# A change to a kernel

A Trainium2 kernel in Tile for eight cores. Each change is traced through the code before it is run; then its result is given, and at the end why.

## The inputs

From the reference program:

~~~python
D_MODEL = 2048
BATCH = 1
SEQ = 512
DEPTH = 1
CHUNK = 64
Q_BLOCK = 128
HEAD_DIM = 64
N_HEADS_DIFF = D_MODEL // (4 * HEAD_DIM)
N_HEADS_SB = D_MODEL // (4 * HEAD_DIM)
N_HEADS_CH = D_MODEL // (4 * HEAD_DIM)
DIFF_WIDTH = N_HEADS_DIFF * 2 * HEAD_DIM
SB_WIDTH = N_HEADS_SB * HEAD_DIM
CH_WIDTH = N_HEADS_CH * HEAD_DIM
MIX_WIDTH = DIFF_WIDTH + SB_WIDTH + CH_WIDTH
QKV_WIDTH = 3 * MIX_WIDTH
LEFT_CHUNKS = 8
BAND = (LEFT_CHUNKS + 1) * CHUNK
MAX_REL = 128
N_REL = (CHUNK - 1) + MAX_REL + 1
D_FF = 5632
CONV_WIDTH = 3
NORM_EPS = 1e-6
SUBLN_EPS = 1e-5
kernel_name = 'hybrid_chunk_causal_diff_sb_band_encoder'
_drawn_inputs = setup_float32
def setup_float32(seed: int = 0) -> dict:
    key = jax.random.key(0)
    ks = jax.random.split(key, 20)
    def nrm(k, shape, scale):
        return jax.random.normal(k, shape, jnp.float32) * scale
    def gain(k, shape):
        return 1.0 + nrm(k, shape, 0.05)
    return {
        'x': nrm(ks[0], (BATCH, SEQ, D_MODEL), 1.0),
        'attn_norm': gain(ks[1], (DEPTH, D_MODEL)),
        'w_qkv': nrm(ks[2], (DEPTH, D_MODEL, QKV_WIDTH), D_MODEL ** -0.5),
        'lambda_q1': nrm(ks[3], (DEPTH, HEAD_DIM), 0.1),
        'lambda_k1': nrm(ks[4], (DEPTH, HEAD_DIM), 0.1),
        'lambda_q2': nrm(ks[5], (DEPTH, HEAD_DIM), 0.1),
        'lambda_k2': nrm(ks[6], (DEPTH, HEAD_DIM), 0.1),
        'diff_subln': gain(ks[7], (DEPTH, 2 * HEAD_DIM)),
        'sb_norm': gain(ks[8], (DEPTH, N_HEADS_SB, HEAD_DIM)),
        'rel_bias': nrm(ks[9], (DEPTH, N_HEADS_CH, N_REL), 0.2),
        'ch_norm': gain(ks[10], (DEPTH, N_HEADS_CH, HEAD_DIM)),
        'w_o': nrm(ks[11], (DEPTH, MIX_WIDTH, D_MODEL), MIX_WIDTH ** -0.5),
        'ffn_norm': gain(ks[12], (DEPTH, D_MODEL)),
        'w_gate': nrm(ks[13], (DEPTH, D_MODEL, D_FF), D_MODEL ** -0.5),
        'w_up': nrm(ks[14], (DEPTH, D_MODEL, D_FF), D_MODEL ** -0.5),
        'conv_w': nrm(ks[15], (DEPTH, CONV_WIDTH, D_FF), CONV_WIDTH ** -0.5),
        'conv_b': nrm(ks[16], (DEPTH, D_FF), 0.02),
        'w_down': nrm(ks[17], (DEPTH, D_FF, D_MODEL), D_FF ** -0.5),
        'final_norm': gain(ks[18], (D_MODEL,)),
    }
def setup_float32(seed=0):
    import zlib
    import numpy as np
    out = dict(_drawn_inputs(seed))
    spreads = {}
    factors = {'lambda_q1': 4.379,
     'lambda_k1': 3.175,
     'lambda_q2': 64.0,
     'sb_norm': 2.939,
     'ch_norm': 2.73,
     'conv_b': 6.856,
     'diff_subln': 4.242,
     'ffn_norm': 3.115}
    for name, (base, spread) in spreads.items():
        noise = np.random.default_rng([zlib.crc32(name.encode()), seed]).standard_normal(out[name].shape)
        drawn = base * np.exp(spread * noise) if base else spread * noise
        out[name] = jnp.asarray(drawn.astype(out[name].dtype))
    for name, factor in factors.items():
        out[name] = (out[name] * factor).astype(out[name].dtype)
    return out
def setup_inputs():
    return {k: jnp.asarray(v).astype(jnp.bfloat16) for k, v in setup_float32(0).items()}
~~~

## The kernel

This version passes the check below.

~~~python
import numpy as np
import concourse.bass as bass
from concourse import mybir
BF = mybir.dt.bfloat16
F32 = mybir.dt.float32
ACT = mybir.ActivationFunctionType
ALU = mybir.AluOpType
AX = mybir.AxisListType
GROUPS = [list(range(8))]
CORES = ("core_a", "core_b", "hbm")
NEG = -30000.0
def input_shard_spec():
    return {
        "w_o": (None, None, CORES),
        "w_gate": (None, None, CORES),
        "w_up": (None, None, CORES),
        "w_down": (None, None, CORES),
        "conv_w": (None, None, CORES),
        "conv_b": (None, CORES),
        "sb_norm": (None, CORES, None),
        "ch_norm": (None, CORES, None),
        "rel_bias": (None, CORES, None),
        "ffn_norm": (None, CORES),
        "final_norm": (CORES,),
    }
def _alibi_table():
    p = np.arange(128)[:, None]
    j = np.arange(512)[None, :]
    dist = np.abs(p - j + 384).astype(np.float32)
    tab = np.stack([-(2.0 ** (-(h + 1))) * dist for h in range(8)]).astype(np.float32)
    mask = (j - 384) // 64 > p // 64
    tab = np.where(mask[None], np.float32(NEG), tab)
    return tab.reshape(8 * 128, 512)
class Timeline:
    def __init__(self):
        self.busy = []
    def reserve(self, at, dur):
        pos = 0
        for n, (b, e) in enumerate(self.busy):
            if at + dur <= b:
                pos = n
                break
            at = max(at, e)
        else:
            pos = len(self.busy)
        self.busy.insert(pos, (at, at + dur))
        return at + dur
def interleave(chains, banks, start, hop=0.2):
    now, free, events = start, banks, {}
    engines = {e: Timeline() for e in "VAP"}
    live = [[g, start, next(g)] for g in chains]
    while live:
        moved = True
        while moved:
            moved = False
            for c in list(live):
                while c[2] is not None and c[2][0] != "burst":
                    kind, arg = c[2][0], c[2][1]
                    if kind == "wait":
                        if arg not in events:
                            break
                        c[1] = max(c[1], events[arg])
                    elif kind == "take":
                        spare = c[2][3] if len(c[2]) > 2 and c[2][2] not in events else 0
                        if free < arg + spare or c[1] > now:
                            break
                        free -= arg
                        c[1] = now
                    elif kind == "give":
                        free += arg
                    elif kind == "set":
                        events[arg] = c[1] + (c[2][2] if len(c[2]) > 2 else 0.0)
                    elif kind == "at":
                        c[1] = max(c[1], arg)
                    elif kind == "ops":
                        last = None
                        for e, d in arg:
                            c[1] = engines[e].reserve(c[1] + (hop if e != last else 0.0), d)
                            last = e
                        c[1] += hop
                    c[2] = next(c[0], None)
                    moved = True
                if c[2] is None:
                    live.remove(c)
        if not live:
            break
        ready = [c for c in live if c[2][0] == "burst"]
        c = next((c for c in ready if c[1] <= now), None)
        if c is None:
            later = [c[1] for c in live if c[2][0] == "burst" or c[2][0] == "take" and c[1] > now]
            assert later, [c[2] for c in live]
            now = min(later)
            continue
        now = max(now, c[1]) + c[2][1]
        c[1] = now
        c[2] = next(c[0], None)
        if c[2] is None:
            live.remove(c)
def kernel(tc, ins, outs):
    nc = tc.nc
    PE, DVE, SC, PL, SP = nc.tensor, nc.vector, nc.scalar, nc.gpsimd, nc.sync
    out = outs[0][0]
    x = ins["x"][0]
    alibi_dram = nc.inline_tensor(_alibi_table(), name="alibi_table")
    relrow_dram = nc.dram_tensor("relrow_scratch", [1, 640], BF)
    SC.preload_act_table_set("natural_log_exp_and_others")
    P = tc.sbuf_pool(name="persist", bufs=1)
    pp = P.__enter__()
    psA_cm = tc.psum_pool(name="ps", bufs=1)
    ps = psA_cm.__enter__()
    def bank(shape, dt=F32, name="pb"):
        return ps.tile(shape, dt, tag="bank", bufs=8, name=name)
    wo = pp.tile([128, 16, 256], BF, name="wo")
    wgu = pp.tile([128, 16, 1408], BF, name="wgu")
    wd = pp.tile([128, 8, 5, 256], BF, name="wd")
    wd6 = pp.tile([128, 4, 256], BF, name="wd6")
    ygd = [pp.tile([128, 8, 256], BF, name=f"ygd{h}") for h in range(2)]
    ygs = [pp.tile([128, 8, 256], BF, name=f"ygs{h}") for h in range(2)]
    xg = [[pp.tile([128, 8, 256], BF, name=f"xg{h}_0"), pp.tile([128, 8, 130], F32, name=f"xg{h}_1")] for h in range(2)]
    x1T = pp.tile([128, 2, 512], BF, name="x1T")
    xsend = [[pp.tile([128, 256], BF, name=f"xsend{h}_0"), pp.tile([128, 130], F32, name=f"xsend{h}_1")] for h in range(2)]
    ph1_cm = tc.sbuf_pool(name="ph1", bufs=1)
    p1 = ph1_cm.__enter__()
    w1 = p1.tile([128, 16, 2, 3, 64], BF, name="w1")
    w2 = p1.tile([128, 16, 3, 128], BF, name="w2")
    wd_flat = wd[:].rearrange("p r t d -> p (r t d)")
    x0 = p1.tile([128, 2, 2048], BF, name="x0")
    xs = [x0[:], wd_flat[:, 0:4096].rearrange("p (b d) -> p b d", b=2)]
    hT = [p1.tile([128, 16, 256], BF, name=f"hT{h}") for h in range(2)]
    xcol = p1.tile([128, 4, 256], BF, name="xcol")
    ones_f = pp.tile([128, 128], F32, name="ones_f")
    DVE.memset(ones_f[:], 1.0)
    ones_b = pp.tile([128, 128], BF, name="ones_b")
    DVE.memset(ones_b[:], 1.0)
    ident = pp.tile([128, 128], BF, name="ident")
    PL.affine_select(out=ident[:], in_=ones_f[:], pattern=[[-1, 128]], compare_op=ALU.is_equal, fill=0.0, base=0, channel_multiplier=1)
    anti = pp.tile([128, 128], BF, name="anti")
    PL.affine_select(out=anti[:], in_=ones_f[:], pattern=[[1, 128]], compare_op=ALU.is_equal, fill=0.0, base=-127, channel_multiplier=1)
    anti96 = pp.tile([96, 96], BF, name="anti96")
    PL.affine_select(out=anti96[:], in_=ones_f[0:96, 0:96], pattern=[[1, 96]], compare_op=ALU.is_equal, fill=0.0, base=-95, channel_multiplier=1)
    nones = pp.tile([128, 128], BF, name="nones")
    DVE.memset(nones[:], -1.0)
    negU = pp.tile([128, 128], BF, name="negU")
    PL.affine_select(out=negU[:], in_=nones[:], pattern=[[-1, 128]], compare_op=ALU.is_ge, fill=0.0, base=0, channel_multiplier=1)
    ones_d = pp.tile([128, 128], BF, name="ones_d")
    DVE.memset(ones_d[:], 1.0 / 128)
    ones_s = pp.tile([128, 128], BF, name="ones_s")
    DVE.memset(ones_s[:], 0.0)
    DVE.memset(ones_s[0:64, 0:64], 1.0 / 64)
    DVE.memset(ones_s[64:128, 64:128], 1.0 / 64)
    onec = pp.tile([128, 1], BF, name="onec")
    DVE.memset(onec[:], 1.0)
    nhalf = pp.tile([128, 2], F32, name="nhalf")
    DVE.memset(nhalf[:], -0.5)
    eps6 = pp.tile([128, 1], F32, name="eps6")
    DVE.memset(eps6[:], 1e-6)
    eps2k = pp.tile([128, 1], F32, name="eps2k")
    DVE.memset(eps2k[:], 2048e-6)
    eps5 = pp.tile([128, 1], F32, name="eps5")
    DVE.memset(eps5[:], 1e-5)
    relrow = pp.tile([1, 640], BF, name="relrow")
    DVE.memset(relrow[:], 1.0)
    def load_x(h, c, n=512):
        SP.dma_start(
            out=xs[h][:, :, c * n:(c + 1) * n],
            in_=x[h * 256:(h + 1) * 256, c * n:(c + 1) * n].rearrange("(b p) d -> p b d", p=128),
        )
    wq = ins["w_qkv"][0]
    wq1 = wq[:, 3072:6144].rearrange("(k p) (s c) -> p k s c", p=128, c=512)
    wq2 = wq[:, 0:3072].rearrange("(k p) (s c) -> p k s c", p=128, c=1024)
    def load_w1(c):
        for k in range(4 * c, 4 * c + 4):
            SP.dma_start(out=w1[:, k].rearrange("p t s c -> p (t s) c"), in_=wq1[:, k, :, bass.ds(pid * 64, 64)])
    def load_w2(c):
        for k in range(4 * c, 4 * c + 4):
            SP.dma_start(out=w2[:, k], in_=wq2[:, k, :, bass.ds(pid * 128, 128)])
    lamv = pp.tile([128, 4, 64], BF, name="lamv")
    alibi = pp.tile([128, 512], BF, name="alibi")
    prow = pp.tile([6, 128], BF, name="prow")
    DVE.memset(prow[:], 0.0)
    prow2 = pp.tile([24, 128], BF, name="prow2")
    DVE.memset(prow2[:], 0.0)
    gfin = pp.tile([128, 256], BF, name="gfin")
    grow = pp.tile([16, 128], BF, name="grow")
    relb = pp.tile([2, 96], BF, name="relb")
    load_x(0, 0, 256)
    load_x(0, 1, 256)
    load_x(0, 1)
    SP.dma_start(out=grow[:], in_=ins["attn_norm"][0].rearrange("(k p) -> k p", p=128))
    load_x(0, 2)
    SP.dma_start(out=relb[:], in_=ins["rel_bias"][0, 0].rearrange("(a p) -> a p", p=96))
    load_x(0, 3)
    load_x(1, 0)
    pid = SP.partition_id()
    for c in range(4):
        load_w1(c)
    load_x(1, 1)
    for c in range(4):
        load_w2(c)
    load_x(1, 2)
    load_x(1, 3)
    gcol_f = pp.tile([128, 16], F32, name="gcol_f")
    def gains():
        gcol_p = bank([128, 16], BF, name="gcol_p")
        PE.transpose(gcol_p[:], grow[:], ident[0:16, 0:16])
        DVE.tensor_copy(gcol_f[:], gcol_p[:])
    def cw(j, t, m):
        c = 6 + 5 * j + t if t < 5 else 26 + j
        return prm[0:m, c:c + 1]
    prm = pp.tile([128, 32], F32, name="prm")
    neglam = pp.tile([128, 1], F32, name="neglam")
    gy_f = pp.tile([128, 2], F32, name="gy_f")
    gffn_f = pp.tile([128, 2], F32, name="gffn_f")
    gfin_f = pp.tile([128, 256], F32, name="gfin_f")
    def lambda_column(after):
        lam2 = pp.tile([128, 2, 64], F32, name="lam2")
        d = DVE.tensor_tensor(lam2[:], lamv[:, 0:4:2, :], lamv[:, 1:4:2, :], ALU.mult)
        tc.add_manual_dep(d.ins, after.ins.name, mybir.DependencyInfo(mybir.DependencyClass.Sync, mybir.DependencyReason.DATA), reason="order")
        lams = pp.tile([128, 2], F32, name="lams")
        DVE.tensor_reduce(lams[:], lam2[:], AX.X, ALU.add)
        lame = pp.tile([128, 2], F32, name="lame")
        SC.activation(lame[:], lams[:], ACT.Exp)
        DVE.tensor_tensor(neglam[:], lame[:, 1:2], lame[:, 0:1], ALU.subtract)
        DVE.tensor_scalar(neglam[:], neglam[:], -0.2, None, ALU.add)
    def load_parameters():
        SC.dma_start(out=prow[2:3, :], in_=ins["diff_subln"][0:1, :])
        SC.dma_start(out=prow[3:4, 0:64], in_=ins["sb_norm"][0, 0:1, :])
        SC.dma_start(out=prow[3:4, 64:128], in_=ins["ch_norm"][0, 0:1, :])
        SC.dma_start(out=prow[4:6, :], in_=ins["ffn_norm"][0].rearrange("(a p) -> a p", p=128))
        for i, n in enumerate(("lambda_q1", "lambda_k1", "lambda_q2", "lambda_k2")):
            PL.dma_start(out=lamv[:, i, :], in_=ins[n][0:1, :].broadcast_to([128, 64]))
    def load_conv():
        for j in range(4):
            cv = ins["conv_w"][0, j, :] if j < 3 else ins["conv_b"][0, :]
            SP.dma_start(out=prow2[5 * j:5 * j + 5, :], in_=cv[0:640].rearrange("(t p) -> t p", p=128))
        SP.dma_start(out=prow2[20:23, 0:64], in_=ins["conv_w"][0, :, 640:704])
        SP.dma_start(out=prow2[23:24, 0:64], in_=ins["conv_b"][0:1, 640:704])
        SP.dma_start(out=gfin[:], in_=ins["final_norm"].rearrange("(o d) -> o d", o=1).broadcast_to([128, 256]))
    def parameters():
        prm_p = bank([128, 8], BF, name="prm_p")
        PE.transpose(prm_p[:, 0:6], prow[:], ident[0:6, 0:6])
        DVE.tensor_copy(prm[:, 0:6], prm_p[:, 0:6])
        DVE.tensor_scalar(gy_f[:, 0:1], prm[:, 2:3], 0.8, None, ALU.mult)
        DVE.tensor_copy(gy_f[:, 1:2], prm[:, 3:4])
        DVE.tensor_scalar(gffn_f[:], prm[:, 4:6], 2048.0 ** 0.5, None, ALU.mult)
    def conv_parameters():
        cv_p = bank([128, 24], BF, name="cv_p")
        PE.transpose(cv_p[:], prow2[:], ident[0:24, 0:24])
        DVE.tensor_copy(prm[:, 6:30], cv_p[:])
        DVE.tensor_scalar(gfin_f[:], gfin[:], 2048.0 ** 0.5, None, ALU.mult)
    qbc = p1.tile([128, 2, 512], BF, name="qbc")
    qa = p1.tile([128, 2, 512], BF, name="qa")
    for q in (qbc, qa):
        DVE.memset(q[64:128, 0, :], 0.0)
        DVE.memset(q[0:64, 1, :], 0.0)
    kbc = p1.tile([128, 512], BF, name="kbc")
    ka = p1.tile([128, 512], BF, name="ka")
    vbc = p1.tile([128, 4, 2, 64], BF, name="vbc")
    va = p1.tile([128, 4, 128], BF, name="va")
    rb2 = [pp.tile([128, 256], F32, name=f"rb{h}") for h in range(2)]
    rst = [p1.tile([128, 2], F32, name=f"rst{h}") for h in range(2)]
    def broadcast_rows(pool, r, dst):
        rh = pool.tile([128, 2], BF, name="rh", tag="rh", bufs=2)
        DVE.tensor_copy(rh[:], r[:])
        parts = pool.tile([128, 2, 2], F32, name="rpt", tag="rpt", bufs=2)
        DVE.tensor_copy(parts[:, 0, :], rh[:])
        DVE.tensor_tensor(parts[:, 1, :], r[:], rh[:], ALU.subtract)
        dg = pool.tile([128, 2, 2, 128], BF, name="dgr", tag="dgr", bufs=1)
        for l in range(2):
            for b in range(2):
                DVE.tensor_scalar(dg[:, l, b, :], ident[:], parts[:, l, b:b + 1], None, ALU.mult)
        def finish():
            rp = bank([128, 256], name="rp")
            for l in range(2):
                PE.matmul(rp[:], ones_b[:], dg[:, l].rearrange("p b c -> p (b c)"), start=l == 0, stop=l == 1)
            DVE.tensor_copy(dst[:], rp[:])
        return finish
    ssq = [p1.tile([128, 2, 4], F32, name=f"ssq{h}") for h in range(2)]
    def square_x(h, cs, c):
        for b in range(2):
            SC.activation(wd_flat[:, 4096:4096 + 2048][:, cs], xs[h][:, b, cs], ACT.Square, accum_out=ssq[h][:, b, c:c + 1])
    def rms_x(h, n):
        lg = p1.tile([128, 2], F32, name=f"lg{h}")
        if n > 1:
            DVE.tensor_reduce(lg[:], ssq[h][:, :, 0:n], AX.X, ALU.add)
            src = lg
        else:
            src = ssq[h][:, :, 0]
        SC.activation(lg[:], src if n == 1 else lg[:], ACT.Ln, scale=1.0 / 2048, bias=eps6[:])
        SC.activation(rst[h][:], lg[:], ACT.Exp, scale=-0.5)
    def transpose_chunk(h, c):
        tp = bank([128, 4, 256], BF, name="tp")
        for j in range(4):
            for b in range(2):
                PE.transpose(tp[:, j, b * 128:(b + 1) * 128], xs[h][:, b, (4 * c + j) * 128:(4 * c + j + 1) * 128], ident[:])
        return tp
    def evac_chunk(h, c, tp):
        if (h, c) in ((0, 1), (1, 2)):
            for j in range(4):
                SC.activation(hT[h][:, 4 * c + j, :], tp[:, j, :], ACT.Copy, scale=gcol_f[:, 4 * c + j:4 * c + j + 1])
        else:
            DVE.tensor_tensor(hT[h][:, 4 * c:4 * c + 4, :], tp[:], gcol_f[:, 4 * c:4 * c + 4].unsqueeze(2).broadcast_to([128, 4, 256]), ALU.mult)
    def qk_steps(h, g, ks, qk):
        for k in ks:
            if g == 1:
                lq, lk = (w1[:, k, t, 0:2].rearrange("p s c -> p (s c)") for t in range(2))
            else:
                lq, lk = w2[:, k, 0, :], w2[:, k, 1, :]
            st, sp = k == 0, k == 15
            PE.matmul(qk[:, 0, :], lq, hT[h][:, k, :], start=st, stop=sp, skip_group_check=True)
            last = PE.matmul(qk[:, 1, :], lk, hT[h][:, k, :], start=False, stop=sp, skip_group_check=True)
        return last
    def v_steps(h, g, ks, vv):
        for k in ks:
            rv = w1[:, k, :, 2, :] if g == 1 else w2[:, k, 2, :]
            for b in range(2):
                PE.matmul(vv[:, 2 * h + b, :], hT[h][:, k, b * 128:(b + 1) * 128], rv, start=k == 0 and b == 0 and h == 0, stop=k == 15, skip_group_check=True)
    def qkv_evac(h, g, qk, vv):
        q, kk, v = (qbc, kbc, vbc) if g == 1 else (qa, ka, va)
        cs = slice(h * 256, h * 256 + 256)
        lo, hi = slice(0, 64), slice(64, 128)
        DVE.scalar_tensor_tensor(q[lo, 0, cs], qk[lo, 0, :], 0.125, rb2[h][lo], ALU.mult, ALU.mult)
        if g == 1:
            DVE.tensor_tensor(kk[lo, cs], qk[hi, 0, :], rb2[h][hi], ALU.mult)
            DVE.scalar_tensor_tensor(q[hi, 1, cs], qk[lo, 1, :], 0.125, rb2[h][lo], ALU.mult, ALU.mult)
            d = DVE.tensor_tensor(kk[hi, cs], qk[hi, 1, :], rb2[h][hi], ALU.mult)
        else:
            DVE.scalar_tensor_tensor(q[hi, 1, cs], qk[hi, 0, :], 0.125, rb2[h][hi], ALU.mult, ALU.mult)
            d = DVE.tensor_tensor(kk[:, cs], qk[:, 1, :], rb2[h][:], ALU.mult)
        for b in range(2):
            o = v[:, 2 * h + b]
            if g == 1:
                o = o.rearrange("p s c -> p (s c)")
            SC.activation(o, vv[:, 2 * h + b, :], ACT.Copy, scale=rst[h][:, b:b + 1])
        return d
    def qkv_tiles():
        return bank([128, 2, 256], name="qk")
    def v_tile():
        return bank([128, 4, 128], name="vv")
    def band_table():
        relc = pp.tile([96, 2], BF, name="relc")
        relc_p = bank([96, 2], BF, name="relc_p")
        PE.transpose(relc_p[:], relb[:], ident[0:2, 0:2])
        DVE.tensor_copy(relc[:], relc_p[:])
        return lambda: band_finish(relc)
    def band_finish(relc):
        relp = bank([1, 192], name="relp")
        PE.matmul(relp[:, 0:96], relc[:, 1:2], anti96[:], start=True, stop=True)
        PE.matmul(relp[:, 96:192], relc[:, 0:1], anti96[:], start=False, stop=True, skip_group_check=True)
        DVE.tensor_copy(relrow[:, 383:575], relp[:])
        DVE.tensor_scalar(relrow[:, 0:383], relrow[:, 0:383], relrow[:, 383:384], None, ALU.mult)
        DVE.tensor_scalar(relrow[:, 575:640], relrow[:, 575:640], relrow[:, 574:575], None, ALU.mult)
        PL.dma_start(out=relrow_dram[:, :], in_=relrow[:])
        band = pp.tile([128, 512], BF, name="band")
        src = relrow_dram[0:1, 0:512]
        PL.dma_start(out=band[:], in_=bass.AP(src.tensor, src.offset, [[1, 128], [1, 512]]))
        PL.memset(band[64:128, 448:512], NEG)
        return band
    def pv(oT, rows, cols, lhs, rhs, first):
        PE.matmul(oT[rows, 0, cols], lhs, rhs, start=first, stop=True, skip_group_check=True)
    def stick_breaking(h, oT):
        blocks = [(0, 256), (1, 128)] if h == 0 else [(0, 256), (1, 256), (2, 256), (3, 128)]
        tiles = [blocks[i:i + 2] for i in range(0, len(blocks), 2)]
        where = {}
        zs, sps, aas = [], [], []
        def diag_off(kb):
            return where[kb][1] + (128 if kb == 2 * h + 1 and where[kb][2] == 256 else 0)
        def mask(t, kb):
            d = t[:, diag_off(kb):diag_off(kb) + 128]
            PL.affine_select(out=d, in_=d, pattern=[[1, 128]], compare_op=ALU.is_gt, fill=0.0, base=0, channel_multiplier=-1)
        def scores():
            for ti, bl in enumerate(tiles):
                W = sum(w for _, w in bl)
                z = bank([128, W], name="z")
                off = 0
                for i, (kb, w) in enumerate(bl):
                    PE.matmul(z[:, off:off + w], kbc[:, kb * 128:(kb + 1) * 128], qbc[:, 0, h * 256 + 256 - w:h * 256 + 256], start=i == 0, stop=True, skip_group_check=True)
                    where[kb] = (ti, off, w)
                    off += w
                zs.append(z)
            for ti, bl in enumerate(tiles):
                W = sum(w for _, w in bl)
                e = p1.tile([128, 512], F32, name="sbe", tag="sbe", bufs=3)
                DVE.tensor_scalar(e[:, :W], zs[ti][:], 40.0, None, ALU.min)
                SC.activation(e[:, :W], e[:, :W], ACT.Exp)
                SC.activation(e[:, :W], e[:, :W], ACT.Ln, bias=1.0)
                sp = x0[:, 0, (h + ti) * 512:(h + ti + 1) * 512]
                DVE.tensor_tensor(sp[:, :W], zs[ti][:], e[:, :W], ALU.max)
                sps.append(sp)
        def masks(ts):
            for kb in (2 * h, 2 * h + 1):
                mask(ts[where[kb][0]], kb)
        def suffix():
            for kb, w in blocks:
                ti, off, _ = where[kb]
                PE.matmul(zs[ti][:, off:off + w], negU[:], sps[ti][:, off:off + w], start=False, stop=True, skip_group_check=True)
                for kb2, w2_ in blocks[kb + 1:]:
                    t2, o2, _ = where[kb2]
                    PE.matmul(zs[ti][:, off + w - w2_:off + w], nones[:], sps[t2][:, o2:o2 + w2_], start=False, stop=True, skip_group_check=True)
            for ti, bl in enumerate(tiles):
                W = sum(w for _, w in bl)
                a = x0[:, 1, (h + ti) * 512:(h + ti + 1) * 512]
                SC.activation(a[:, :W], zs[ti][:], ACT.Exp)
                aas.append(a)
        def values():
            for n, (kb, w) in enumerate(blocks):
                ti, off, _ = where[kb]
                pv(oT, slice(0, 64), slice(256 - w, 256), vbc[:, kb, 0, :], aas[ti][:, off:off + w], n == 0)
        return scores, suffix, values, lambda: masks(sps), lambda: masks(aas)
    def softmax_block(i, maps, table, flipm, kk, name):
        W = (i + 1) * 128
        nm = len(maps)
        negm = p1.tile([128, 2], F32, name=name + "m", tag=name + "m", bufs=2)
        ls = p1.tile([128, 2], F32, name=name + "l", tag=name + "l", bufs=2)
        e = p1.tile([128, nm, 512], BF, name=name + "e", tag=name + "e", bufs=2)
        joint = nm * W <= 512
        if joint:
            s = bank([128, nm, W], name="s")
            tiles = [(s, m) for m in range(nm)]
        else:
            tiles = [(bank([128, 1, W], name="s"), 0) for m in range(nm)]
        pt = tiles[0][0][:].rearrange("p m w -> p (m w)")[:, 0:W]
        dg = p1.tile([128, 2, 128], BF, name=name + "d", tag=name + "d", bufs=2)
        pts = p1.tile([128, 512], BF, name=name + "p", tag=name + "p", bufs=2)
        def scores():
            for m, q in enumerate(maps):
                s, j = tiles[m]
                PE.matmul(s[:, j, :], q[:, i * 128:(i + 1) * 128], kk[:, 0:W], start=j == 0, stop=False, skip_group_check=True)
                PE.matmul(s[:, j, :], flipm[:], table[:, 384 - i * 128:512], start=False, stop=True, skip_group_check=True)
                if not joint:
                    DVE.tensor_reduce(negm[:, m:m + 1], s[:, 0, :], AX.X, ALU.max, negate=True)
            if joint:
                DVE.tensor_reduce(negm[:, 0:nm], tiles[0][0][:], AX.X, ALU.max, negate=True)
            for m in range(nm):
                s, j = tiles[m]
                SC.activation(e[:, m, :W], s[:, j, :], ACT.Exp, bias=negm[:, m:m + 1], accum_out=ls[:, m:m + 1])
            rl = p1.tile([128, 2], F32, name=name + "r", tag=name + "r", bufs=2)
            DVE.reciprocal(rl[:, 0:nm], ls[:, 0:nm])
            if nm == 2:
                DVE.tensor_tensor(rl[:, 1:2], rl[:, 1:2], neglam[:], ALU.mult)
            for m in range(nm):
                DVE.tensor_scalar(dg[:, m, :], ident[:], rl[:, m:m + 1], None, ALU.mult)
        def normalise():
            first = True
            for kb in range(i + 1):
                for m in range(nm):
                    PE.matmul(pt[:, kb * 128:(kb + 1) * 128], e[:, m, kb * 128:(kb + 1) * 128], dg[:, m, :], start=first, stop=True, skip_group_check=True)
                    first = False
            if nm == 2:
                DVE.tensor_copy(pts[:, :W], pt)
            else:
                SC.activation(pts[:, :W], pt, ACT.Copy)
        return scores, normalise, pts
    def attention_block(i, oT, started, diff):
        if diff:
            scores, normalise, pts = softmax_block(i, [qa[:, 0, :], qa[:, 1, :]], alibi, ident, ka, "a")
        else:
            scores, normalise, pts = softmax_block(i, [qbc[:, 1, :]], band, anti, kbc, "c")
        def values():
            cols = slice((i % 2) * 128, (i % 2) * 128 + 128)
            for kb in range(i + 1):
                w = pts[:, kb * 128:(kb + 1) * 128]
                if diff:
                    pv(oT, slice(0, 128), cols, va[:, kb, :], w, not started)
                else:
                    pv(oT, slice(64, 128), cols, vbc[:, kb, 1, :], w, not started)
                started.append(1)
        return scores, normalise, values
    def head_norm(oT, ones, eps, g, ysend):
        sq = p1.tile([128, 256], BF, name="sq", tag="sq", bufs=2)
        SC.activation(sq[:], oT[:, 0, :], ACT.Square)
        def finish():
            ss = oT[:, 1, :]
            PE.matmul(ss, ones[:], sq[:], start=False, stop=True, skip_group_check=True)
            r = p1.tile([128, 256], F32, name="rr", tag="rr", bufs=1)
            SC.activation(r[:], ss, ACT.Ln, bias=eps[:])
            SC.activation(r[:], r[:], ACT.Exp, scale=-0.5)
            DVE.scalar_tensor_tensor(ysend[:], oT[:, 0, :], g, r[:], ALU.mult, ALU.mult)
        return finish
    korder = list(range(0, 16, 2)) + list(range(1, 16, 2))
    vshared = {}
    def ffn_steps(h, t, gu, ns):
        first = None
        for n in ns:
            k = korder[n]
            xk = xg[h][k % 2][:, k // 2, :].bitcast(BF)[:, 0:256]
            if t < 5:
                for i in range(2):
                    d = PE.matmul(gu[:, i, :], wgu[:, k, i * 768 + t * 128:i * 768 + (t + 1) * 128], xk, start=n == 0 and i == 0, stop=n == 15, skip_group_check=True)
            else:
                d = PE.matmul(gu[:, 0, :], wgu[:, k, 640:768], xk, start=n == 0, stop=n == 15)
            first = first or d
        return first
    def ffn_matmul(h, t):
        gu = bank([128, 2, 256], name="gu")
        first = ffn_steps(h, t, gu, range(16))
        tc.add_manual_dep(first.ins, vshared["last"].ins.name, mybir.DependencyInfo(mybir.DependencyClass.NoSync, mybir.DependencyReason.DATA), reason="order")
        return gu
    def rms_x1(h, pool):
        st = pool.tile([128, 2], F32, name="st", tag="st", bufs=2)
        DVE.tensor_reduce(st[:], xg[h][1][:, :, 128:130].rearrange("p r b -> p b r"), AX.X, ALU.add)
        DVE.tensor_scalar(st[:], st[:], 2048e-6, None, ALU.add)
        PL.tensor_tensor(st[:], st[:], nhalf[:], ALU.pow)
        return broadcast_rows(pool, st, rb2[h])
    ys_d = [p1.tile([128, 256], BF, name=f"ysd{h}") for h in range(2)]
    ys_s = [p1.tile([128, 256], BF, name=f"yss{h}") for h in range(2)]
    with tc.collective(replica_groups=GROUPS, shared_outs=[t[:] for t in ygd + ygs + xg[0] + xg[1]], sems=8) as cc:
        def send(dst, src, sem):
            inc = cc.remote_dma_broadcast_einops(dst[:], src[:], remote_sem=sem, repeat="R p f -> S p R f")
            cc.wait_inc(sem, inc, acquire=[dst[:]])
        class OutProj:
            def __init__(self, h):
                self.h = h
                self.sq = p1.tile([128, 2, 256], BF, name="sqx", tag="sqx", bufs=1)
                self.xo = [bank([128, 2, 256], name="xo") for _ in range(2)]
            def residual(self, m):
                for b in range(2):
                    PE.matmul(self.xo[m][:, 0, b * 128:(b + 1) * 128], xcol[:, 2 * self.h + b, m * 128:(m + 1) * 128], ident[:], start=b == 0, stop=False, skip_group_check=True)
            def heads(self, m, diff, rs):
                src, base = (ygd, 0) if diff else (ygs, 8)
                for r in rs:
                    PE.matmul(self.xo[m][:, 0, :], wo[:, base + r, m * 128:(m + 1) * 128], src[self.h][:, r, :], start=False, stop=diff and r == 7, skip_group_check=True)
            def done(self, m):
                h, xo = self.h, self.xo[m][:, 0, :]
                DVE.tensor_scalar(xsend[h][m][:].bitcast(BF)[:, 0:256], xo, gffn_f[:, m:m + 1], None, ALU.mult)
                if m == 0:
                    send(xg[h][0], xsend[h][0], cc.sems[4 + 2 * h])
                SC.activation(self.sq[:, m, :], xo, ACT.Square)
                SC.activation(x1T[:, m, h * 256:h * 256 + 256], xo, ACT.Copy)
            def sumsq(self):
                h = self.h
                s1 = self.xo[0][:, 1, 0:2]
                for m in range(2):
                    for b in range(2):
                        self.last = PE.matmul(s1[:, b:b + 1], self.sq[:, m, b * 128:(b + 1) * 128], onec[:], start=False, stop=m == 1, skip_group_check=True)
                DVE.tensor_copy(xsend[h][1][:, 128:130], s1)
                send(xg[h][1], xsend[h][1], cc.sems[5 + 2 * h])
        qk1, qk3, vv1 = qkv_tiles(), qkv_tiles(), v_tile()
        with tc.manual_schedule(engines={mybir.EngineType.PE, mybir.EngineType.DVE, mybir.EngineType.Activation, mybir.EngineType.Pool}):
            def qkv1(h, c):
                ks = range(4 * c, 4 * c + 4)
                qk_steps(h, 1, ks, (qk1, qk3)[h])
                v_steps(h, 1, ks, vv1)
            tps = [transpose_chunk(0, 0)]
            gains()
            evac_chunk(0, 0, tps[0])
            tp = transpose_chunk(0, 1)
            evac_chunk(0, 1, tp)
            tps = [transpose_chunk(0, 2)]
            band_rows = band_table()
            tps.append(transpose_chunk(0, 3))
            evac_chunk(0, 2, tps[0])
            band = band_rows()
            evac_chunk(0, 3, tps[1])
            tp = transpose_chunk(1, 0)
            square_x(0, slice(0, 2048), 0)
            rms_x(0, 1)
            square_x(1, slice(0, 512), 0)
            load_parameters()
            pid_g = PL.partition_id()
            PL.dma_start(out=alibi[:], in_=alibi_dram[bass.ds(pid_g * 128, 128), :])
            qkv1(0, 0)
            evac_chunk(1, 0, tp)
            rows = broadcast_rows(p1, rst[0], rb2[0])
            qkv1(0, 1)
            qkv1(1, 0)
            rows()
            for c in (2, 3):
                qkv1(0, c)
            qkv_evac(0, 1, qk1, vv1)
        paced = []
        def pace(d, n=5):
            if len(paced) >= n:
                tc.add_manual_dep(d.ins, paced[-n].ins.name, mybir.DependencyInfo(mybir.DependencyClass.Sync, mybir.DependencyReason.DATA), reason="pace")
            paced.append(d)
        SP.dma_start(out=xcol[:], in_=x[:, bass.ds(pid * 256, 256)].rearrange("(b p) d -> p b d", p=128))
        wo_d = ins["w_o"][0]
        SP.dma_start(out=wo[:, 0:8, :], in_=wo_d[0:1024, :].rearrange("(r p) d -> p r d", p=128))
        SP.dma_start(out=wo[0:64, 8:16, :], in_=wo_d[1024:1536, :].rearrange("(r p) d -> p r d", p=64))
        SP.dma_start(out=wo[64:128, 8:16, :], in_=wo_d[1536:2048, :].rearrange("(r p) d -> p r d", p=64))
        load_conv()
        for lo, hi in ((0, 384), (384, 704)):
            for c in range(8):
                rows, ks = slice(c * 256, (c + 1) * 256), slice(2 * c, 2 * c + 2)
                for name, off, e in (("w_gate", 0, hi), ("w_up", 768, min(hi, 640))):
                    pace(SP.dma_start(out=wgu[:, ks, off + lo:off + e], in_=ins[name][0, rows, lo:e].rearrange("(k p) f -> p k f", p=128)))
                if lo:
                    pace(SP.dma_start(out=wgu[:, ks, 704:768], in_=ins["w_up"][0, rows, 640:704].rearrange("(k p) f -> p k f", p=128)))
        oTs, oTd, gus = {}, {}, {}
        starts = {("s", 0): [], ("s", 1): [], ("d", 0): [], ("d", 1): []}
        def sb_chain(h):
            nz = h + 1
            yield "wait", f"q{h}"
            if h:
                yield "wait", "sb0"
            yield "take", nz + 1, "oTd0", 2 * h
            oTs[h] = bank([128, 2, 256], name="oTs")
            scores, suffix, values, mask_s, mask_a = stick_breaking(h, oTs[h])
            yield "set", f"oTs{h}"
            yield "burst", 0.2 * nz
            scores()
            for d in (0.0, 0.12)[:nz][::-1]:
                yield "ops", [("V", 0.47 + d), ("A", 0.82 + 2 * d), ("V", 0.47 + d)]
            yield "burst", 0.0
            mask_s()
            yield "ops", [("P", 0.5)]
            yield "burst", 1.05 if h else 0.3
            suffix()
            yield "ops", [("A", 0.4 * nz)]
            yield "burst", 0.0
            mask_a()
            yield "ops", [("P", 0.5)]
            yield "burst", 0.3 * nz
            values()
            yield "give", nz
            yield "set", f"sb{h}"
        def softmax_chain(i, diff):
            h = i // 2
            nb = 2 if diff and i >= 2 else 1
            yield "wait", f"qa{h}" if diff else f"oTs{h}"
            if not diff and i >= 2:
                yield "wait", f"c{i - 2}"
            if diff and i % 2:
                yield "wait", f"oTd{h}"
            yield "take", nb + (diff and i % 2 == 0), "oTd0", 0 if h == 0 else 2
            if diff and i % 2 == 0:
                oTd[h] = bank([128, 2, 256], name="oTd")
                yield "set", f"oTd{h}"
            oT = oTd[h] if diff else oTs[h]
            scores, normalise, values = attention_block(i, oT, starts["d" if diff else "s", h], diff)
            yield "burst", (0.14 * (i + 1)) * (1 + diff)
            scores()
            red, ex = 0.07 + 0.13 * (i + 1), 0.23 + 0.105 * (i + 1)
            if diff:
                yield "ops", [("V", 2 * red), ("A", 2 * ex), ("V", 0.5)]
            else:
                yield "ops", [("V", red), ("A", ex), ("V", 0.25)]
            yield "burst", 0.066 * (i + 1) * (1 + diff)
            normalise()
            yield "ops", [("V" if diff else "A", red)]
            yield "burst", 0.066 * (i + 1)
            values()
            yield "give", nb
            yield "set", f"{'d' if diff else 'c'}{i}"
        def norm_chain(h, diff):
            for e in (["prm", f"d{2 * h}", f"d{2 * h + 1}"] if diff else ["prm", f"sb{h}", f"c{2 * h}", f"c{2 * h + 1}"]):
                yield "wait", e
            if diff:
                f = head_norm(oTd[h], ones_d, eps5, gy_f[:, 0:1], ys_d[h])
            else:
                f = head_norm(oTs[h], ones_s, eps6, gy_f[:, 1:2], ys_s[h])
            yield "ops", [("A", 0.26)]
            yield "burst", 0.14
            f()
            yield "ops", [("A", 0.7), ("V", 0.4)]
            if diff:
                send(ygd[h], ys_d[h], cc.sems[2 * h + 1])
            else:
                send(ygs[h], ys_s[h], cc.sems[2 * h])
            yield "set", f"yg{'d' if diff else 's'}{h}", 3.4
            yield "give", 1
        def qkv_chain(h):
            if h == 0:
                vshared[0] = v_tile()
            else:
                yield "wait", "qkv0"
                yield "take", 1
            qk, vv = qkv_tiles(), vshared[0]
            for k in range(16):
                yield "at", 16.3 + 0.65 * k
                yield "burst", 0.392
                d = qk_steps(h, 2, [k], qk)
                if h == 0 and k == 8:
                    lambda_column(d)
                v_steps(h, 2, [k], vv)
            qkv_evac(h, 2, qk, vv)
            yield "set", f"qkv{h}"
            yield "ops", [("A", 0.5), ("V", 1.1)]
            yield "set", f"qa{h}"
            yield "give", 1 + h
        def out_chain(h):
            if h:
                yield "wait", "x1T0"
            yield "wait", f"ygs{h}"
            yield "take", 2
            o = OutProj(h)
            for m in range(2):
                yield "burst", 0.14
                o.residual(m)
                for j in range(2):
                    yield "burst", 0.522
                    o.heads(m, False, range(4 * j, 4 * j + 4))
            yield "wait", f"ygd{h}"
            for m in range(2):
                for j in range(2):
                    yield "burst", 0.522
                    o.heads(m, True, range(4 * j, 4 * j + 4))
                o.done(m)
                if m == 0:
                    yield "set", f"x{h}_0", 4.0
            yield "set", f"x1T{h}"
            yield "ops", [("A", 0.52)]
            yield "burst", 0.06
            o.sumsq()
            vshared["last"] = o.last
            yield "ops", [("V", 0.6)]
            yield "set", f"x{h}_1", 3.4
            yield "give", 2
        def ffn_chain(t):
            yield "wait", "x0_0" if t < 4 else "d3"
            yield "take", 1
            yield "at", 46.0 if t < 3 else 57.0
            gus[t] = bank([128, 2, 256], name="gu")
            for n in range(16):
                if n == 8:
                    yield "wait", "x0_1"
                yield "burst", 0.262
                ffn_steps(0, t, gus[t], [n])
        def rms_chain():
            yield "wait", "x0_1"
            f = rms_x1(0, p1)
            yield "ops", [("V", 0.2), ("P", 0.66), ("V", 0.9)]
            yield "take", 2
            yield "burst", 0.262
            f()
            yield "burst", 0.1
            conv_parameters()
            yield "give", 2
        def first_chain():
            arrive = (0.0, 16.6, 26.8, 27.6)
            for c in range(4):
                if c:
                    yield "at", arrive[c]
                    yield "take", 1
                    yield "burst", 0.56
                    evac_chunk(1, c, transpose_chunk(1, c))
                    yield "ops", [("A", 1.44)] if c == 2 else [("V", 1.14)]
                    yield "give", 1
                    for k in range(4 * c, 4 * c + 4):
                        yield "burst", 0.392
                        qk_steps(1, 1, [k], qk3)
                        v_steps(1, 1, [k], vv1)
                        if k % 4 == 1:
                            yield "ops", [("A", 1.22)]
                            square_x(1, slice(c * 512, (c + 1) * 512), c)
                            if c == 3:
                                rms_x(1, 4)
                                rows = broadcast_rows(p1, rst[1], rb2[1])
            yield "ops", [("V", 0.6)]
            yield "take", 1
            yield "burst", 0.262
            rows()
            yield "give", 1
            qkv_evac(1, 1, qk3, vv1)
            yield "ops", [("V", 1.8)]
            yield "set", "q1"
            yield "give", 2
        def start_chain():
            yield "ops", [("V", 1.0)]
            yield "set", "q0"
            yield "at", 20.0
            yield "take", 1
            yield "burst", 0.13
            parameters()
            yield "ops", [("V", 0.3)]
            yield "give", 1
            yield "set", "prm"
        chains = [rms_chain(), norm_chain(0, False), norm_chain(0, True),
                  sb_chain(0), softmax_chain(0, False), softmax_chain(1, False),
                  softmax_chain(0, True), softmax_chain(1, True),
                  start_chain(), qkv_chain(0),
                  norm_chain(1, False), norm_chain(1, True), sb_chain(1), softmax_chain(2, False), softmax_chain(3, False),
                  first_chain(), out_chain(0), softmax_chain(2, True), softmax_chain(3, True), qkv_chain(1),
                  out_chain(1), ffn_chain(0), ffn_chain(1), ffn_chain(2), ffn_chain(3), ffn_chain(4)]
        with tc.manual_schedule(engines={mybir.EngineType.PE, mybir.EngineType.Activation, mybir.EngineType.Pool}):
            interleave(chains, 4, 16.3)
        wdd = ins["w_down"][0].rearrange("(r f) d -> r f d", r=8)
        for r in range(8):
            pace(SP.dma_start(out=wd[:, r], in_=wdd[r, 0:640, :].rearrange("(t p) d -> p t d", p=128)), 2)
        for o in range(2):
            pace(SP.dma_start(out=wd6[o * 64:o * 64 + 64], in_=wdd[o:8:2, 640:704, :].rearrange("r p d -> p r d")), 2)
    ph1_cm.__exit__(None, None, None)
    ph2_cm = tc.sbuf_pool(name="ph2", bufs=1, reuse_waits="tile")
    p2 = ph2_cm.__enter__()
    actg = [[p2.tile([128, 8, 256], BF, name=f"ag{h}_{t}") for t in range(6)] for h in range(2)]
    og = [p2.tile([128, 8, 129], F32, name=f"og{i}") for i in range(4)]
    with tc.collective(replica_groups=GROUPS, shared_outs=[t[:] for a in actg for t in a[:5]] + [a[5][0:64] for a in actg] + [t[:] for t in og], sems=16) as cc:
        def send2(dst, src, sem):
            inc = cc.remote_dma_broadcast_einops(dst[:], src[:], remote_sem=sem, repeat="R p f -> S p R f")
            cc.wait_inc(sem, inc, acquire=[dst[:]])
        halo = [p2.tile([128, 2], BF, name=f"halo{t}") for t in range(6)]
        def ffn_act(h, t, gu, before):
            m = 128 if t < 5 else 64
            g = p2.tile([128, 2, 258], BF, name="gs", tag="gs", bufs=3)
            if h == 0:
                DVE.memset(g[0:m, 0, 0:2], 0.0)
            else:
                DVE.tensor_copy(g[0:m, 0, 0:2], halo[t][0:m, :])
            if t < 5:
                DVE.tensor_tensor(g[:, :, 2:258], gu[:], rb2[h][:].unsqueeze(1).broadcast_to([128, 2, 256]), ALU.mult)
            else:
                DVE.tensor_tensor(g[0:64, 0, 2:258], gu[0:64, 0, :], rb2[h][0:64], ALU.mult)
                DVE.tensor_tensor(g[0:64, 1, 2:258], gu[64:128, 0, :], rb2[h][64:128], ALU.mult)
            if h == 0:
                DVE.tensor_copy(halo[t][0:m, :], g[0:m, 0, 256:258])
            c = p2.tile([128, 256], BF, name="cs", tag="cs", bufs=3)
            SC.activation(c[0:m], g[0:m, 0, 2:258], ACT.Copy, scale=cw(2, t, m))
            before()
            DVE.scalar_tensor_tensor(c[0:m], g[0:m, 0, 1:257], cw(1, t, m), c[0:m], ALU.mult, ALU.add)
            DVE.scalar_tensor_tensor(c[0:m], g[0:m, 0, 0:256], cw(0, t, m), c[0:m], ALU.mult, ALU.add)
            s = p2.tile([128, 256], BF, name="ss", tag="ss", bufs=3)
            SC.activation(s[0:m], c[0:m], ACT.Silu, bias=cw(3, t, m))
            def finish():
                a = p2.tile([128, 256], BF, name="as", tag="as", bufs=6)
                DVE.tensor_tensor(a[0:m], s[0:m], g[0:m, 1, 2:258], ALU.mult)
                send2(actg[h][t][0:m], a[0:m], cc.sems[h * 6 + t])
                if t == 5:
                    SP.dma_start(out=actg[h][5][64:128, 0:8:2, :], in_=actg[h][5][0:64, 1:8:2, :])
            return finish
        def down_tile(i):
            h, b = i // 2, i % 2
            cs = slice(b * 128, b * 128 + 128)
            dn = bank([128, 256], name="dn")
            first = True
            for t in range(5):
                for r in range(8):
                    PE.matmul(dn[:], actg[h][t][:, r, cs], wd[:, r, t, :], start=first, stop=False)
                    first = False
            for m in range(2):
                PE.matmul(dn[:, m * 128:(m + 1) * 128], x1T[:, m, i * 128:(i + 1) * 128], ident[:], start=False, stop=False, skip_group_check=True)
            for r in range(4):
                PE.matmul(dn[:], actg[h][5][:, 2 * r, cs], wd6[:, r, :], start=False, stop=r == 3)
            return dn
        def send_tile(i, dn):
            os_ = p2.tile([128, 129], F32, name="os", tag="os", bufs=2)
            jk = p2.tile([128, 256], BF, name="jk", tag="jk", bufs=2)
            SC.activation(jk[:], dn[:], ACT.Square, accum_out=os_[:, 128:129])
            DVE.tensor_tensor(os_[:].bitcast(BF)[:, 0:256], dn[:], gfin_f[:], ALU.mult)
            send2(og[i], os_, cc.sems[12 + i])
        def final_tile(i):
            st = p2.tile([128, 1], F32, name="fst", tag="fst", bufs=2)
            DVE.tensor_reduce(st[:], og[i][:, :, 128:129].rearrange("p r o -> p (r o)"), AX.X, ALU.add)
            SC.activation(st[:], st[:], ACT.Sqrt, bias=eps2k[:])
            DVE.reciprocal(st[:], st[:])
            o = p2.tile([128, 8, 256], BF, name="fo", tag="fo", bufs=2)
            for n, (a, b) in enumerate(((0, 2), (2, 4), (4, 8))):
                if n == 1:
                    SC.activation(o[:, a:b, :], og[i][:, a:b, :].bitcast(BF)[:, :, 0:256], ACT.Copy, scale=st[:])
                else:
                    DVE.tensor_scalar(o[:, a:b, :], og[i][:, a:b, :].bitcast(BF)[:, :, 0:256], st[:], None, ALU.mult)
                SP.dma_start(out=out[i * 128:(i + 1) * 128, a * 256:b * 256], in_=o[:, a:b, :].rearrange("p r d -> p (r d)"))
        with tc.manual_schedule():
            tiles = [(h, t) for h in range(2) for t in range(6)]
            gus = [gus[t] for t in range(5)]
            pending = lambda: None
            for n, ht in enumerate(tiles):
                if n == 2:
                    finish_rms = rms_x1(1, p2)
                if n == 3:
                    finish_rms()
                if n + 5 < len(tiles):
                    gus.append(ffn_matmul(*tiles[n + 5]))
                pending = ffn_act(*ht, gus[n], pending)
            pending()
            SC.preload_act_table_set("sqrt_and_others")
            for i in range(4):
                dn = down_tile(i)
                if i == 3:
                    final_tile(2)
                send_tile(i, dn)
                if i in (1, 2):
                    final_tile(i - 1)
            final_tile(3)
    ph2_cm.__exit__(None, None, None)
    psA_cm.__exit__(None, None, None)
    P.__exit__(None, None, None)
~~~

## The check

Each version is built for the chip and then run in the instruction-level simulator with its race detector on. The run must end, and the outputs must be finite and agree with the reference within bounds. A version can fail by a data race, a semaphore race, a deadlock, NaN or inf, wrong values, a read of memory that it has not written, or a refusal by the build. The simulator fills memory that was never written with NaN and refuses most reads of bytes that still belong to an earlier tile. Tile gives a tile its slot at its first write; tiles of one tag take their slots in the order in which the code first writes them, while other ready work may be reordered; a deadlock over slots is found when the kernel is built.

## Change 1, to the kernel above

~~~diff
--- before.py
+++ after.py
@@ -295,7 +295,7 @@
                 PE.transpose(tp[:, j, b * 128:(b + 1) * 128], xs[h][:, b, (4 * c + j) * 128:(4 * c + j + 1) * 128], ident[:])
         return tp
     def evac_chunk(h, c, tp):
-        if (h, c) in ((0, 1), (1, 2)):
+        if (h, c) == (0, 1):
             for j in range(4):
                 SC.activation(hT[h][:, 4 * c + j, :], tp[:, j, :], ACT.Copy, scale=gcol_f[:, 4 * c + j:4 * c + j + 1])
         else:
@@ -667,12 +667,13 @@
                 yield "take", 1
             qk, vv = qkv_tiles(), vshared[0]
             for k in range(16):
-                yield "at", 16.3 + 0.65 * k
+                yield "at", 16.9 + 0.64 * k
                 yield "burst", 0.392
                 d = qk_steps(h, 2, [k], qk)
                 if h == 0 and k == 8:
                     lambda_column(d)
                 v_steps(h, 2, [k], vv)
+            yield "wait", f"q{h}"
             qkv_evac(h, 2, qk, vv)
             yield "set", f"qkv{h}"
             yield "ops", [("A", 0.5), ("V", 1.1)]
@@ -699,7 +700,7 @@
                 if m == 0:
                     yield "set", f"x{h}_0", 4.0
             yield "set", f"x1T{h}"
-            yield "ops", [("A", 0.52)]
+            yield "ops", [("V", 0.39), ("A", 0.26)]
             yield "burst", 0.06
             o.sumsq()
             vshared["last"] = o.last
@@ -727,14 +728,14 @@
             conv_parameters()
             yield "give", 2
         def first_chain():
-            arrive = (0.0, 16.6, 26.8, 27.6)
+            arrive = (0.0, 17.0, 27.2, 28.0)
             for c in range(4):
                 if c:
                     yield "at", arrive[c]
                     yield "take", 1
                     yield "burst", 0.56
                     evac_chunk(1, c, transpose_chunk(1, c))
-                    yield "ops", [("A", 1.44)] if c == 2 else [("V", 1.14)]
+                    yield "ops", [("V", 1.14)]
                     yield "give", 1
                     for k in range(4 * c, 4 * c + 4):
                         yield "burst", 0.392
~~~

### Trace

1. The hunks, in order.
 - `evac_chunk`: chunk (1,2) moves from four `SC.activation` copies to one `DVE.tensor_tensor`. It touches a `tp` bank, `gcol_f` and `hT[1][:, 8:12, :]`.
 - `qkv_chain`: the modelled "at" becomes 16.9 + 0.64k, and `yield "wait", f"q{h}"` stands before `qkv_evac(h, 2, ...)`.
 - `out_chain`: the modelled ops before `sumsq` change.
 - `first_chain`: the arrivals become 17.0, 27.2 and 28.0, and chunk 2 is modelled on V.
 No tile, tag, semaphore or shape is added.

2. Is the moved evacuation legal? `hT[h][:, 4 * c:4 * c + 4, :]` at c=2 is [128,4,256]. `tp` is [128,4,256] bf16, 2048 bytes, one bank. `gcol_f[:, 8:12]` is broadcast to the same shape. One tensor input is in PSUM, the other in SBUF, and the output is in SBUF. The Trainium skill's PSUM page permits VectorE reads of any dtype there and at most one PSUM tensor input. The product equals the scaled copy. `gains()` wrote `gcol_f` in the first block. Legal.

3. Who waits on it? The DVE write depends on the eight chunk-2 transposes and on `gcol_f`, and the later `qk_steps(1, 1, [8..11])` depend on the write. Tile tracks these through `tp` and `hT[1]`. DVE is absent from the second block's `engines`, so Tile places it among ready work; its inputs lie earlier in the code, so no cycle forms.

4. Can the new wait lock up `interleave`? For h=0, `q0` comes from `start_chain` at about 16.3+0.2+1.0+0.2 = 17.7, before k=15 at 26.5. For h=1, `q1` comes from `first_chain`, which takes one bank for c=2, one for c=3 and one for `rows()`. Does `qkv_chain(1)` starve it, holding qk and vv? Four banks start free, beside qk3, vv1, vv and qk. Chain 0 gives qk back, so five circulate and `qkv_chain(1)` takes one, leaving four. The other holders before `q1` are `start_chain` and the h=0 stick-breaking, softmax, norm and `out_chain(0)` chains. Their events are q0, qa0, prm, yg*0 and others that these chains set among themselves, none of which needs q1. They give back, so `first_chain` gets its bank.

5. Do the ffn chains, which never give, grab banks too early? They need `x0_0`, after `ygd0` plus two diff bursts plus 4.0, near 46. `q1` falls near 44 by the same rough count. If four are held, four remain; `softmax_chain(2, True)` needs three once sb1 returns two and the band chains return theirs. `out_chain(1)` needs `ygs1`, later than sb1 by a norm and 3.4, so it does not take its pair first.

6. Does code order still write before reading? `qkv_evac(1, 2)` reads `rb2[1]` and `rst[1]`. `rows()` and `rms_x(1, 4)` are emitted before `"set", "q1"`, so the new wait guarantees that order, whatever the model's times.

7. `qk_steps(1, 2, [k])` has no such event: k=8 needs chunk 2 emitted, k=12 needs chunk 3. `qkv_chain(1)` starts near 26.9. Chunk 2 is emitted at about 27.2+0.56 = 27.8, when at most k=2 or so has gone. Then V is modelled behind the 1.1 of `qkv_evac`, roughly 27.8 to 28.9, giving about 30.2. Trips k=8 and 9, the A op of 1.22 and trips 10 and 11 put chunk 3 near 34 to 35.6.

8. How far is `qkv_chain(1)` by then? It stands last among the candidates for PE. From 26.9 to 35.6 there are 8.7 units; `first_chain` takes 2.7, the two diff softmax chains about 1.4, and `out_chain(0)` up to 2.4 once it has its banks. The remainder, 2.2 to 4.6, is six to eleven trips. Trip k=12 stays behind, but the margin is thin and rests on estimated times.

9. PSUM slots: each "give" follows emission of its bank's last reader (`evac_chunk` before `give`, `qkv_evac` before `give`), so at most eight `bank` tiles are live in code order. The longer hold of qk and vv at h=1 is counted by the model. The shared vv is started only at `k == 0 and b == 0 and h == 0`, so h=1 adds into clear columns.

10. The `out_chain` ops tuple only moves `sumsq` in PE order. Its reads of `self.sq` follow both `done(m)` calls, in code and through Tile.

11. Weighing: no certain fault appears. The riskiest access is `hT[1]` chunk 3 at k=12, held in order by PE priority and not by an event. The evacuation's reads of `rb2[1]` are closed by `yield "wait", f"q{h}"`. A pass is expected, with the residual risk an unwritten read.

Verdict before the run: it passes the check (chance of passing: 82 in 100).

### Result

The version passed the check.

## Why change 1 passed

A near version read memory that it had not written, or went out of bounds:

~~~text
concourse.bass_interp.WorkerFailure: Worker process crashed during simulation: 1 (exit code 1), 2 (exit code 1), 3 (exit code 1), 4 (exit code 1), 5 (exit code 1), 6 (exit code 1), 7 (exit code 1), 8 (exit code 1)
Worker 1 raised RuntimeError: Attempt to read data for sbuf tensor rb1_230 (id: 64) accessed memory that's uninitialized
(The other workers' errors are in this exception's `raised`, and on stderr.)
~~~

From that version to this one:

~~~diff
--- before.py
+++ after.py
@@ -674,4 +674,5 @@
                     lambda_column(d)
                 v_steps(h, 2, [k], vv)
+            yield "wait", f"q{h}"
             qkv_evac(h, 2, qk, vv)
             yield "set", f"qkv{h}"
~~~

The change could most easily have broken at `qkv_evac(1, 2, qk, vv)`, which multiplies by `rb2[1]` and scales by `rst[1]`. Both are filled from `first_chain`: `rms_x(1, 4)` writes `rst[1]`, and `rows()`, the `finish` that `broadcast_rows` returns, writes `rb2[1]` with `DVE.tensor_copy(dst[:], rp[:])`. `interleave` emits code in an order set by modelled times, bank takes, chain order and events, and Tile's dependencies follow that order, so a read emitted before its write does not wait for that write. This rule comes from the code and from Tile's access tracking.

In the earlier kernel only modelled times, bank takes and chain order put `rows()` first. The change moves those times and adds `yield "wait", f"q{h}"` before the evacuation. For h=1 the chain then stops until `yield "set", "q1"`, which `first_chain` reaches only after `rows()` and `qkv_evac(1, 1, qk3, vv1)`.

The near version differs in that one line. It stopped with `rb1_230` uninitialized; the tile named `rb1` is `rb2[1]`. The message does not name the reader, but the code leaves only this evacuation, emitted before `rows()`: `qkv_evac(1, 1, qk3, vv1)` follows `rows()` in its own chain, and the `ffn_act` calls for h=1 stand after `interleave` has ended.

The matmuls of `qkv_chain(1)` need no such wait for the scale, which is applied at evacuation. They do need `hT[1]`, whose chunks 1 to 3 are placed ahead of them by modelled times, bank takes and chain order, with no event.

On a chip. No chip run of this version is shown, and a pass in the simulator leaves that open.

The trace in hindsight. The forecast was right. Step 6 decided it: `"set", "q1"` follows `rms_x(1, 4)` and `rows()`.

Step 4 is incomplete: "one bank for c=2, one for c=3 and one for `rows()`" leaves out c=1; `first_chain` makes four takes.

Step 10 is false in "only moves `sumsq` in PE order". The tuple now reserves 0.39 on V and 0.26 on A in place of 0.52 on A, so other chains' modelled times can shift too.

Step 5 is false in "They need `x0_0`" for one of the five ffn chains: `ffn_chain(4)` waits for `d3`.

Step 11 calls chunk 3 at k=12 the riskiest access. The near run does not contradict it, since that version lacks the wait that step 11 credits with closing the reads of `rb2[1]`. The pass settles the doubt about chunk 3 for this schedule.

Steps 5, 7 and 8 rest on estimated times; the pass does not confirm their figures.

To carry over. When modelled times in a host-side interleaver change, check that each read shared between chains is emitted after its write because of an event, since a read emitted first gets no dependency on that write.
